# Attention scores computed per pair of query tiles, with row-tiled rotary products and a hand-ordered TensorE stream through the attention loop

A Trainium2 kernel in Tile, reviewed for correctness before it was run.

## The reference

~~~python
import math
import jax, jax.numpy as jnp
from jax import lax
import numpy as np
D_MODEL = 1024
BATCH = 1
SEQ = 1024
DEPTH = 2
GRID_W = 64
CTX_LEN = 256
N_MIXERS = 2
NORM_EPS = 1e-6
MLA_HEADS = 8
QK_NOPE = 128
QK_ROPE = 64
V_DIM = 128
Q_LORA = 256
KV_LORA = 128
MLA_WIDTH = MLA_HEADS * V_DIM
MLA_IN_WIDTH = Q_LORA + KV_LORA + QK_ROPE + MLA_WIDTH
ROPE_AXIS_DIM = QK_ROPE // 2
ROPE_THETA = 10000.0
Q_BLOCK = 128
FOURIER_WIDTH = D_MODEL
FOURIER_GROUPS = 8
FOURIER_GROUP_DIM = FOURIER_WIDTH // FOURIER_GROUPS
N_MLA_LAYERS = (DEPTH + 1) // 2
N_FOURIER_LAYERS = DEPTH // 2
ADA_STD = 0.5 * D_MODEL ** -0.5
kernel_name = "hybrid_mla_fourier_gated_prefix_dit"
def rms_norm(x, g):
    xf = x.astype(jnp.float32)
    y = xf * lax.rsqrt(jnp.mean(xf * xf, axis=-1, keepdims=True) + NORM_EPS)
    return (y * g.astype(jnp.float32)).astype(x.dtype)
def axial_rope_tables(row, col):
    inv_freq = 1.0 / (ROPE_THETA ** (jnp.arange(0, ROPE_AXIS_DIM, 2, dtype=jnp.float32) / ROPE_AXIS_DIM))
    ang_r = row.astype(jnp.float32)[:, None] * inv_freq[None, :]
    ang_c = col.astype(jnp.float32)[:, None] * inv_freq[None, :]
    return jnp.cos(ang_r), jnp.sin(ang_r), jnp.cos(ang_c), jnp.sin(ang_c)
def _rotate(t, cos, sin):
    t1, t2 = jnp.split(t, 2, axis=-1)
    return jnp.concatenate([t1 * cos - t2 * sin, t2 * cos + t1 * sin], axis=-1)
def apply_axial_rope(t, tables):
    cos_r, sin_r, cos_c, sin_c = [a.astype(t.dtype)[None, :, None, :] for a in tables]
    t_r, t_c = jnp.split(t, 2, axis=-1)
    return jnp.concatenate([_rotate(t_r, cos_r, sin_r), _rotate(t_c, cos_c, sin_c)], axis=-1)
def mla_query(c_q, g_qa, w_qup):
    b, t, _ = c_q.shape
    q = (rms_norm(c_q, g_qa) @ w_qup).reshape(b, t, MLA_HEADS, QK_NOPE + QK_ROPE)
    return q[..., :QK_NOPE], q[..., QK_NOPE:]
def mla_keyvalue(c_kv, g_kva, w_kvup):
    b, t, _ = c_kv.shape
    kv = (rms_norm(c_kv, g_kva) @ w_kvup).reshape(b, t, MLA_HEADS, QK_NOPE + V_DIM)
    return kv[..., :QK_NOPE], kv[..., QK_NOPE:]
def assemble_keys(k_nope, k_pe):
    return jnp.concatenate([k_nope, jnp.broadcast_to(k_pe, k_nope.shape[:-1] + (QK_ROPE,))], axis=-1)
def dense_attention(q, k, v):
    scale = 1.0 / math.sqrt(QK_NOPE + QK_ROPE)
    s = jnp.einsum('bqhd,bkhd->bhqk', q, k).astype(jnp.float32) * scale
    p = jax.nn.softmax(s, axis=-1).astype(v.dtype)
    return jnp.einsum('bhqk,bkhd->bqhd', p, v)
def latent_attention(q, k_lat, v_lat, k_ctx, v_ctx):
    b, t, h, dk = q.shape
    k_all = jnp.concatenate([k_ctx, k_lat], axis=1)
    v_all = jnp.concatenate([v_ctx, v_lat], axis=1)
    nb = t // Q_BLOCK
    qb = q.reshape(b, nb, Q_BLOCK, h, dk).transpose(1, 0, 2, 3, 4)
    o = lax.map(lambda qblk: dense_attention(qblk, k_all, v_all), qb)
    return o.transpose(1, 0, 2, 3, 4).reshape(b, t, h * V_DIM)
def fourier_mix(u, w_in, w_out):
    proj = u @ w_in
    z, gate = proj[..., :FOURIER_WIDTH], proj[..., FOURIER_WIDTH:]
    b, t, _ = z.shape
    zg = z.reshape(b, t, FOURIER_GROUPS, FOURIER_GROUP_DIM).astype(jnp.float32)
    y = jnp.fft.fftn(zg, axes=(1, 3), norm="ortho").real.astype(u.dtype).reshape(b, t, FOURIER_WIDTH)
    return (y * jax.nn.silu(gate)) @ w_out
def ada_params(cond_act, w, b):
    mod = cond_act @ w + b
    return jnp.split(mod, 3, axis=-1)
def setup_inputs(seed: int = 0) -> dict:
    key = jax.random.key(seed)
    ks = jax.random.split(key, 16)
    n = jax.random.normal
    f32 = jnp.float32
    return {
        "x": n(ks[0], (BATCH, SEQ, D_MODEL), f32),
        "c": n(ks[1], (BATCH, D_MODEL), f32),
        "ctx": n(ks[2], (BATCH, CTX_LEN, D_MODEL), f32),
        "c_ctx": n(ks[3], (D_MODEL,), f32),
        "norm_g": 1.0 + 0.02 * n(ks[4], (DEPTH, D_MODEL), f32),
        "w_ada": ADA_STD * n(ks[5], (DEPTH, D_MODEL, 3 * D_MODEL), f32),
        "b_ada": 0.02 * n(ks[6], (DEPTH, 3 * D_MODEL), f32),
        "mla_w_in": D_MODEL ** -0.5 * n(ks[7], (N_MLA_LAYERS, D_MODEL, MLA_IN_WIDTH), f32),
        "mla_g_qa": 1.0 + 0.02 * n(ks[8], (N_MLA_LAYERS, Q_LORA), f32),
        "mla_w_qup": Q_LORA ** -0.5 * n(ks[9], (N_MLA_LAYERS, Q_LORA, MLA_HEADS * (QK_NOPE + QK_ROPE)), f32),
        "mla_g_kva": 1.0 + 0.02 * n(ks[10], (N_MLA_LAYERS, KV_LORA), f32),
        "mla_w_kvup": KV_LORA ** -0.5 * n(ks[11], (N_MLA_LAYERS, KV_LORA, MLA_HEADS * (QK_NOPE + V_DIM)), f32),
        "mla_w_out": MLA_WIDTH ** -0.5 * n(ks[12], (N_MLA_LAYERS, MLA_WIDTH, D_MODEL), f32),
        "fno_w_in": D_MODEL ** -0.5 * n(ks[13], (N_FOURIER_LAYERS, D_MODEL, 2 * FOURIER_WIDTH), f32),
        "fno_w_out": FOURIER_WIDTH ** -0.5 * n(ks[14], (N_FOURIER_LAYERS, FOURIER_WIDTH, D_MODEL), f32),
        "final_g": 1.0 + 0.02 * n(ks[15], (D_MODEL,), f32),
    }
def reference(x, c, ctx, c_ctx, norm_g, w_ada, b_ada, mla_w_in, mla_g_qa, mla_w_qup, mla_g_kva,
              mla_w_kvup, mla_w_out, fno_w_in, fno_w_out, final_g):
    n_tok = x.shape[1]
    rows = n_tok // GRID_W
    row = jnp.repeat(jnp.arange(rows, dtype=jnp.int32), GRID_W)
    col = jnp.tile(jnp.arange(GRID_W, dtype=jnp.int32), rows)
    rope = axial_rope_tables(row, col)
    act_lat = jax.nn.silu(c)
    act_ctx = jax.nn.silu(c_ctx)
    h_lat, h_ctx = x, ctx
    kv_lo, kv_hi = Q_LORA, Q_LORA + KV_LORA
    pe_hi = kv_hi + QK_ROPE
    for i in range(DEPTH):
        mixer = i % N_MIXERS
        idx = i // N_MIXERS
        ctx_later = any(j % N_MIXERS == 0 for j in range(i + 1, DEPTH))
        sh_l, sc_l, gt_l = ada_params(act_lat, w_ada[i], b_ada[i])
        u_lat = rms_norm(h_lat, norm_g[i]) * (1.0 + sc_l[:, None, :]) + sh_l[:, None, :]
        sh_c, sc_c, gt_c = ada_params(act_ctx, w_ada[i], b_ada[i])
        if mixer == 0:
            w_in = mla_w_in[idx]
            u_ctx = rms_norm(h_ctx, norm_g[i]) * (1.0 + sc_c) + sh_c
            p_lat = u_lat @ w_in
            qn_l, qp_l = mla_query(p_lat[..., :kv_lo], mla_g_qa[idx], mla_w_qup[idx])
            kn_l, v_l = mla_keyvalue(p_lat[..., kv_lo:kv_hi], mla_g_kva[idx], mla_w_kvup[idx])
            kp_l = apply_axial_rope(p_lat[..., None, kv_hi:pe_hi], rope)
            q_l = jnp.concatenate([qn_l, apply_axial_rope(qp_l, rope)], axis=-1)
            k_l = assemble_keys(kn_l, kp_l)
            if ctx_later:
                p_ctx = u_ctx @ w_in
            else:
                p_ctx = u_ctx @ w_in[:, kv_lo:pe_hi]
                p_ctx = jnp.concatenate([jnp.zeros(p_ctx.shape[:-1] + (kv_lo,), p_ctx.dtype), p_ctx], axis=-1) if False else p_ctx
            off = 0 if not ctx_later else kv_lo
            kn_c, v_c = mla_keyvalue(p_ctx[..., off:off + KV_LORA], mla_g_kva[idx], mla_w_kvup[idx])
            k_c = assemble_keys(kn_c, p_ctx[..., None, off + KV_LORA:off + KV_LORA + QK_ROPE])
            o_lat = latent_attention(q_l, k_l, v_l, k_c, v_c)
            y_lat = (o_lat * jax.nn.silu(p_lat[..., pe_hi:])) @ mla_w_out[idx]
            if ctx_later:
                qn_c, qp_c = mla_query(p_ctx[..., :kv_lo], mla_g_qa[idx], mla_w_qup[idx])
                q_c = jnp.concatenate([qn_c, qp_c], axis=-1)
                b_, t_c = h_ctx.shape[0], h_ctx.shape[1]
                o_ctx = dense_attention(q_c, k_c, v_c).reshape(b_, t_c, MLA_WIDTH)
                y_ctx = (o_ctx * jax.nn.silu(p_ctx[..., pe_hi:])) @ mla_w_out[idx]
                h_ctx = h_ctx + gt_c * y_ctx
            h_lat = h_lat + gt_l[:, None, :] * y_lat
        else:
            y_lat = fourier_mix(u_lat, fno_w_in[idx], fno_w_out[idx])
            if ctx_later:
                u_ctx = rms_norm(h_ctx, norm_g[i]) * (1.0 + sc_c) + sh_c
                h_ctx = h_ctx + gt_c * fourier_mix(u_ctx, fno_w_in[idx], fno_w_out[idx])
            h_lat = h_lat + gt_l[:, None, :] * y_lat
    return rms_norm(h_lat, final_g)
_drawn_inputs = setup_inputs
def setup_inputs(seed=0):
    import zlib
    import numpy as np
    out = dict(_drawn_inputs(seed))
    spreads = {}
    factors = {'ctx': 8.0,
     'c_ctx': 4.702,
     'norm_g': 8.0,
     'b_ada': 4.481,
     'mla_g_qa': 8.0,
     'mla_w_qup': 3.496,
     'mla_g_kva': 8.0,
     'final_g': 2.86}
    for name, (base, spread) in spreads.items():
        noise = np.random.default_rng([zlib.crc32(name.encode()), seed]).standard_normal(out[name].shape)
        drawn = base * np.exp(spread * noise) if base else spread * noise
        out[name] = __import__('jax').numpy.asarray(drawn.astype(out[name].dtype))
    for name, factor in factors.items():
        out[name] = (out[name] * factor).astype(out[name].dtype)
    return out
~~~

## The kernel before

This version passed the check below.

Parts that the change does not touch are left out, as marked.

~~~python
import numpy as np
import concourse.bass as bass
import concourse.tile as tile
from concourse import mybir
from concourse.masks import make_identity
F32 = mybir.dt.float32
F32R = mybir.dt.float32r
F16 = mybir.dt.float16
BF16 = mybir.dt.bfloat16
AF = mybir.ActivationFunctionType
ALU = mybir.AluOpType
AX = mybir.AxisListType.X
PSUM = bass.MemoryType.PSUM
DRAM = bass.MemoryType.DRAM
P = 128
D = 1024
T = 1024
NH = 8
NC = 256
NKT = 10
EPS = 1e-6
SCALE = 192.0 ** -0.5
PS14 = 2.0 ** 14
NS5 = 32.0
LAG = 2
NB = 8
LOADS0 = (0, 1, 2, 3, 10, 8, 9, 11, 12, 13)
LOADS = ((14,), (15,), (16,), (17,), (4, 5), (6, 7), (), ())
NORM1 = {4: 4, 5: 6}
TOKENS1 = {6: (0, 1, 2), 7: (3, 4, 5, 6, 7)}
THIRDS = {0: (0, 0, 2), 3: (0, 1, 2), 5: (1, 1, 0), 6: (1, 1, 1)}
SUMS = {5: 0, 8: 1}
def f32(ap):
    return ap.bitcast(F32)
def hybrid_kernel(tc, io, out, dbg=None):
# ... lines 36 to 45 left out
    def pool(name, side=None, space=None):
# ... lines 47 to 53 left out
        cm = tc.tile_pool(**kw)
# ... lines 55 to 59 left out
    def dump(name, ap):
        if dbg and name in dbg:
            nc.sync.dma_start(dbg[name], ap)
    def mm3(ps, trips, start=True, stop=True):
        n = len(trips)
        for i, (l, r) in enumerate(trips):
            mm(ps, l, r, start=start and i == 0, stop=stop and i == n - 1)
    def hl(ah, al, bh, bl):
        return [(ah, bh), (ah, bl), (al, bh)]
    def split(hi, lo, src, eng=tt, scale=None):
        if scale is None:
            act(hi, src, AF.Copy)
# ... lines 72 to 76 left out
    pb = psp.tile([P, 8, 512], F32, name="pb")
    turn = {}
    def bank(*which):
        i = turn.get(which, 0)
        turn[which] = i + 1
        return pb[:, which[i % len(which)], :]
    def banks(n, *which):
        i = turn.get((n, which), 0)
        turn[n, which] = i + 1
# ... lines 86 to 88 left out
    h1d = drp.tile([T, D], F32, name="h1d")
    modd = drp.tile([4, D], F32, name="modd")
    wsd = drp.tile([8, P, 504], F32, name="wsd")
    zod = drp.tile([8, P, 512], F32, name="zod")
    _, pers = pool("pers", "left")
    cc = pers.tile([P, 8, 2], F32, name="cc")
    nc.sync.dma_start(cc, io["cc"])
    cols = pers.tile([P, 35], F32, name="cols")
    nc.sync.dma_start(cols, io["cols"])
    ident = pers.tile([P, P], F32, name="ident")
    make_identity(nc, ident)
    ones = pers.tile([P, P], F32, name="ones")
    nc.gpsimd.memset(ones, 1.0)
    mhalf = pers.tile([P, 4], F32, name="mhalf")
    nc.gpsimd.memset(mhalf, -0.5)
    actc = pers.tile([P, 8, 2], F32, name="actc")
# ... lines 105 to 107 left out
    b1p = pers.tile([P, 8], F32, name="b1p")
    ts(b1p, bsc0, 1.0, None, ALU.add)
    gks = pers.tile([P, 1], F32, name="gks")
    ts(gks, gkva, SCALE, None, ALU.mult)
    sc1 = pers.tile([P, 8], F32, name="sc1")
    sh1 = pers.tile([P, 8], F32, name="sh1")
    s0 = pers.tile([P, 8], F32, name="s0")
    ssx = pers.tile([P, 10], F32, name="ssx")
    dftc = pers.tile([P, P], F32, name="dftc")
    def rstd(pl, ss, n, inv):
        v = pl.tile([P, n], F32, name="rs_v", tag="rs_v", bufs=3)
        r0 = pl.tile([P, n], F32, name="rs_0", tag="rs_0", bufs=3)
        a = pl.tile([P, n], F32, name="rs_a", tag="rs_a", bufs=3)
        r = pl.tile([P, n], F32, name="rs_r", tag="rs_r", bufs=3)
# ... lines 122 to 132 left out
    wqk = wqkp.tile([P, 2, NH, P], F32, name="wqk")
    cq_cm, cqp = pool("cqp", "right")
    cqh = cqp.tile([P, 2, T], F32R, name="cqh")
    cql = cqp.tile([P, 2, T], F32R, name="cql")
    nt_cm, ntp = pool("ntp", "left")
    act32 = ntp.tile([P, 8, 32], F32, name="act32")
    nc.gpsimd.memset(act32, 0.0)
    nc.vector.tensor_copy(act32[:, :, 0:2], actc)
    fold = ntp.tile([P, 2], F32, name="fold")
# ... lines 142 to 145 left out
    def load_wada(j):
        ws_ = []
        for i in range(2):
            w = ntp.tile([P, 4, 256], F32, name="wada", tag="in", bufs=NB)
# ... lines 150 to 152 left out
    def load_x(i):
        ring = 4 <= i < 8
        xt = ntp.tile([P, D], F32, name=f"xn{i}", tag="in" if ring else f"xn{i}", bufs=NB if ring else 1)
# ... lines 156 to 163 left out
    def load_wr(j):
        wr = ntp.tile([P, 448], F32, name="wr", tag="wr", bufs=3)
# ... lines 166 to 171 left out
    uh = up.tile([P, 8, T], F32R, name="uh")
    ul = up.tile([P, 8, T], F32R, name="ul")
    ropec = up.tile([P, 8, 2, 1, 16], F32, name="ropec")
    ropes = up.tile([P, 8, 2, 1, 16], F32, name="ropes")
    wq_cm, wqp = pool("wqp", "right")
    wih = wqp.tile([P, 8, 448], F32R, name="wih")
    wil = wqp.tile([P, 8, 448], F32R, name="wil")
    def normalise(i0, i1):
        n = i1 - i0
        for i in range(i0, i1):
            jk = ntp.tile([P, 512], F32, name="t32", tag="t32", bufs=4).bitcast(BF16)
            act(jk, xn[i], AF.Square, accum_out=ssx[:, i:i + 1])
        r = rstd(ntp, ssx[:, i0:i1], n, 1.0 / D)
        for i in range(i0, i1):
            ts(xn[i], xn[i], r[:, i - i0:i - i0 + 1], None, ALU.mult)
    s2s = ntp.tile([P, 8, 2], F32, name="s2s")
    h2s = ntp.tile([P, 8, 2], F32, name="h2s")
    ada = {}
    def ada_mm(j):
        split(wih[:, j, :], wil[:, j, :], wrs[j], gtt)
        b = bank(5, 6, 7)
        for k in range(8):
            c = 32 * (k % 4)
            mm(b[c:c + 32, 0:256], act32[:, k, :], wad[j][k // 4][:, k % 4, :], start=k < 4, stop=k >= 4)
        row = ntp.tile([P, 256], F32, name="row", tag="row", bufs=2)
        act(row, b[:, 0:256], AF.Copy)
        ada[j] = b, row
    def ada_fold(j):
        b, row = ada.pop(j)
        tb = b[:, 256:260]
        for i in range(2):
            mm(tb[:, 2 * i:2 * i + 2], row[:, i * P:(i + 1) * P], fold, start=True, stop=True)
        ts(s2s[:, j, :], tb[:, 0:2], b1p[:, j:j + 1], ng[:, j:j + 1], ALU.add, ALU.mult)
        ts(h2s[:, j, :], tb[:, 2:4], bsh0[:, j:j + 1], None, ALU.add)
    def to_u(k, tiles, v, hi, lo, eng):
        n = len(tiles) * P
        b = bank(5, 6, 7)
        for i, xt in enumerate(tiles):
            nc.tensor.transpose(b[:, i * P:(i + 1) * P], xt[:, k * P:(k + 1) * P], ident)
        t32 = ntp.tile([P, 512], F32, name="t32", tag="t32", bufs=4)[:, 0:n]
        act(t32, b[:, 0:n], AF.Identity, bias=h2s[:, k, v:v + 1], scale=s2s[:, k, v:v + 1])
        nc.vector.tensor_copy(hi, t32)
        eng(lo, t32, f32(hi), ALU.subtract)
    def to_u_lat(k, bl):
        cs = slice(bl * 512, (bl + 1) * 512)
        to_u(k, [xn[i] for i in range(4 * bl, 4 * bl + 4)], 0, uh[:, k, cs], ul[:, k, cs], gtt if (k + bl) % 2 else tt)
    def p_mm(a, t, k):
        sl = slice(t * P, (t + 1) * P)
        mm3(a[:, 0:448], hl(uh[:, k, sl], ul[:, k, sl], wih[:, k, :], wil[:, k, :]), start=k == 0, stop=k == 7)
    def c_mm(k, uc):
        for t in range(2):
            sl = slice(t * P, (t + 1) * P)
            w = wih[:, k, 256:448], wil[:, k, 256:448]
            for i, (l, r) in enumerate(hl(uc[0][:, sl], uc[1][:, sl], *w)):
                mm(pb[:, 4, t * 192:t * 192 + 192], l, r, start=k + t + i == 0, stop=k == 7 and i == 2, skip_group_check=True)
    normalise(0, 2)
    normalise(2, 4)
    accs = [pb[:, t, :] for t in range(4)]
    ucs = {}
    def to_u_ctx(j):
        ucs[j] = [ntp.tile([P, NC], F32R, name=f"uc{x}", tag=f"uc{x}", bufs=2) for x in "hl"]
        to_u(j, [xn[8], xn[9]], 1, *ucs[j], tt if j % 2 else gtt)
    def p_hi(j, ts_):
        for t in ts_:
            for i, w in enumerate((wih, wil)):
                mm(accs[t][:, 0:448], uh[:, j, t * P:(t + 1) * P], w[:, j, :], start=j + i == 0, stop=False)
    def p_lo(j, ts_):
        for t in ts_:
            mm(accs[t][:, 0:448], ul[:, j, t * P:(t + 1) * P], wih[:, j, :], start=False, stop=j == 7)
    def load_wqk():
        wqT = [ntp.tile([P, 4, 256], F32, name="wqT", tag="in", bufs=NB) for _ in range(2)]
        for i in range(2):
            in_order(nc.sync.dma_start(wqT[i], io["wqT"][:, 4 * i:4 * i + 4, :]))
        wkT = ntp.tile([P, 4, 256], F32, name="wkT", tag="in", bufs=NB).rearrange("p a (b c) -> p (a b) c", c=P)
        in_order(nc.sync.dma_start(wkT, io["wkT"]))
        return wqT, wkT
    def wqk_mm(e, wqT, wkT):
        for hh in range(2):
            b = bank(5, 6, 7)
            for i in range(4):
                h = hh * 4 + i
                mm(b[:, i * P:(i + 1) * P], wqT[h // 4][:, h % 4, e * P:(e + 1) * P], wkT[:, h, :], start=True, stop=True)
            act(wqk[:, e, hh * 4:hh * 4 + 4, :], b.rearrange("p (h c) -> p h c", h=4), AF.Copy, scale=gqa[:, e:e + 1])
    order = tc.manual_schedule(engines={mybir.EngineType.PE})
    order.__enter__()
    ada_mm(0)
    ada_fold(0)
    to_u_lat(0, 0)
    normalise(8, 10)
    for j in range(8):
        for q in LOADS[j]:
            fetch(q)
        if j == 4:
            in_order(nc.sync.dma_start(ropec, io["ropec"]))
            in_order(nc.sync.dma_start(ropes, io["ropes"]))
        if j == 0:
            p_hi(j, range(4))
# ... lines 269 to 276 left out
        if j < 7:
            to_u_lat(j + 1, 0)
        c_mm(j, ucs.pop(j))
        if j == 5:
            wq = load_wqk()
            in_order(nc.sync.dma_start(dftc, io["dftc"]))
        if j in NORM1:
            normalise(NORM1[j], NORM1[j] + 2)
        for k in TOKENS1.get(j, ()):
            to_u_lat(k, 1)
    for e in range(2):
        wqk_mm(e, *wq)
    pcb = [pb[:, 4, t * 192:t * 192 + 192] for t in range(2)]
    close(nt_cm)
    _, gatep = pool("gatep", "left")
    gate = gatep.tile([P, 8, T], F32, name="gate")
    key_cm, keyp = pool("keyp", "left")
    nkh = keyp.tile([P, NC + T], F32R, name="nkh")
    nkl = keyp.tile([P, NC + T], F32R, name="nkl")
    B1 = keyp.tile([P, NC + T], F32R, name="B1")
    B2 = keyp.tile([64, NC + T], F32R, name="B2")
    n16h = keyp.tile([P, NKT, P], F16, name="n16h")
    n16l = keyp.tile([P, NKT, P], F16, name="n16l")
    qpe = keyp.tile([P, 8, 512], F32, name="qpe")
    sta_cm, sta = pool("sta", "left")
    gws = [(sta.tile([P, 8, P], F32R, name="gh0"), sta.tile([P, 8, P], F32R, name="gl0"))]
    raws = [qpe[:, 2 * i:2 * i + 2, :].rearrange("p a (k c) -> p (a k) c", c=P) for i in range(2)]
    nc.sync.dma_start(raws[0], io["wg0"][0])
    nc.sync.dma_start(raws[1], io["wg0"][1])
    split(gws[0][0], gws[0][1], raws[0], gtt)
    pt_cm, ptp = pool("ptp", "left")
    def finish_p(b, t, ctx):
        off = 0 if ctx else 256
        kt = t if ctx else t + 2
        ss = ptp.tile([P, 2], F32, name="ss2", tag="ss2", bufs=3)
        nat = ptp.tile([P, 512], F32, name="nat", tag="nat", bufs=2)
        if ctx:
            nc.vector.memset(ss[:, 0:1], 1.0)
        else:
            act(nat[:, 0:256], b[:, 0:256], AF.Square, accum_out=ss[:, 0:1])
        act(nat[:, 256:384], b[:, off:off + 128], AF.Square, accum_out=ss[:, 1:2])
        pe = b[:, off + 128:off + 192]
        if ctx:
            nc.vector.tensor_copy(nat[:, 384:512].rearrange("p (d c) -> p d c", d=2),
                                  pe.rearrange("p (d c) -> p d c", d=1).broadcast_to([P, 2, 64]))
        else:
            m = ptp.tile([P, 2, 64], F32, name="rp", tag="rp", bufs=2)
            pv = pe.rearrange("p (a b c) -> p a b c", a=2, b=2)
            m0 = m[:, 0, :].rearrange("p (a b c) -> p a b c", a=2, b=2)
            m1 = m[:, 1, :].rearrange("p (a b c) -> p a b c", a=2, b=2)
            tt(m0, pv, ropec[:, t].broadcast_to([P, 2, 2, 16]), ALU.mult)
            stt(m1[:, :, 0, :], pv[:, :, 1, :], -1.0, ropes[:, t, :, 0, :], ALU.mult, ALU.mult)
            tt(m1[:, :, 1, :], pv[:, :, 0, :], ropes[:, t, :, 0, :], ALU.mult)
            gtt(nat[:, 384:512].rearrange("p (d c) -> p d c", d=2), m[:, 0:1, :].broadcast_to([P, 2, 64]),
                m[:, 1:2, :].broadcast_to([P, 2, 64]), ALU.add)
        r = rstd(ptp, ss, 2, [(slice(0, 1), 1.0 / 256), (slice(1, 2), 1.0 / 128)])
        if not ctx:
            ts(nat[:, 0:256], b[:, 0:256], r[:, 0:1], None, ALU.mult)
        kv = nat[:, 256:384]
        ts(kv, b[:, off:off + 128], r[:, 1:2], None, ALU.mult)
        act(n16h[:, kt, :], kv, AF.Copy, scale=NS5)
        stt(n16l[:, kt, :], kv, NS5, n16h[:, kt, :], ALU.mult, ALU.subtract)
        return nat, t, ctx, kt
    def finish_p2(nat, t, ctx, kt):
        tb = bank(7, 1)
        for i in range(2 if ctx else 0, 4):
            nc.tensor.transpose(tb[:, i * P:(i + 1) * P], nat[:, i * P:(i + 1) * P], ident)
        if not ctx:
            dst = slice(t * P, (t + 1) * P)
            split(cqh[:, :, dst], cql[:, :, dst], tb[:, 0:256].rearrange("p (e c) -> p e c", e=2))
        ks = slice(kt * P, (kt + 1) * P)
        split(nkh[:, ks], nkl[:, ks], tb[:, 256:384])
        act(B1[64:128, ks], tb[64:128, 384:512], AF.Copy)
        split(B2[:, ks], B1[0:64, ks], tb[0:64, 384:512])
    fin = [(accs[t], t, False) for t in range(4)] + [(pcb[t], t, True) for t in range(2)]
    accs += [pb[:, i, :] for i in (5, 6, 0, 2)]
    fin2 = []
    def finish(n):
        for _ in range(n):
            fin2.append(finish_p(*fin.pop(0)))
    def turn_p(n):
        for _ in range(n):
            finish_p2(*fin2.pop(0))
            if fin:
                finish(1)
    finish(2)
    for t in range(4, 8):
        for k in range(8):
            p_mm(accs[t], t, k)
        fin.append((accs[t], t, False))
        turn_p(2)
    close(wq_cm)
    stb_cm, stb = pool("stb", "right")
    gws.append((stb.tile([P, 8, P], F32R, name="gh1"), stb.tile([P, 8, P], F32R, name="gl1")))
    def raw_tile():
        return stb.tile([P, 8, P], F32, name="gr", tag="gr", bufs=1)
    turns = [0, 1, "q", 2, 3, 4, 5, 6, 7]
    def gate_w0(n):
        w = gws[n % 2]
        if turns[n] != "q":
            wr = raws[1] if n == 1 else raw_tile()
            if n > 1:
                nc.sync.dma_start(wr, io["wg0"][turns[n]])
            split(*w, wr, gtt)
        else:
            wr = flat(raw_tile())
            nc.sync.dma_start(wr.rearrange("p (e n) -> p e n", e=2), io["w_qpe"])
            for e in range(2):
                cs = slice(e * 512, (e + 1) * 512)
                split(flat(w[0])[:, cs], flat(w[1])[:, cs], wr[:, cs], scale=gqa[:, e:e + 1])
    def ada_third(layer, j, qmp=None):
        a = stb.tile([P, D], F32, name="aacc", tag="aacc", bufs=2)
        nc.gpsimd.memset(a, 0.0)
        nc.sync.dma_start(a[0:1, :], io["b_ada"][layer:layer + 1, j * D:(j + 1) * D])
        for k in range(8):
            for i in range(2):
                cs = slice(i * 512, (i + 1) * 512)
                if qmp is not None and (2 * k + i) % 3 == 2:
                    w = qmp.tile([P, 512], F32, name="qm", tag="qm", bufs=2)
                else:
                    w = stb.tile([P, 512], F32, name="aw", tag="aw", bufs=4)
                nc.sync.dma_start(w, io["w_ada"][layer, k * P:(k + 1) * P, j * D + i * 512:j * D + (i + 1) * 512])
                op = stt(a[:, cs], w, actc[:, k, 0:1], a[:, cs], ALU.mult, ALU.add)
                if k == 0:
                    in_order(op)
        return a
    def mod_rows(pair):
        b = bank(1, 5, 6, 7)
        for c in range(4):
            a = thirds[pair][c // 2][:, (c % 2) * 512:(c % 2) * 512 + 512]
            mm(b[32 * c:32 * c + 32, :], ones[:, 0:32], a, start=True, stop=True)
        row = qmp.tile([P, 512], F32, name="row", tag="row", bufs=1)
        act(row, b, AF.Copy)
        nc.sync.dma_start(modd[2 * pair:2 * pair + 2, :].rearrange("a (h c) -> (a h) c", h=2), row[0:P:32, :])
    def gt_load(layer, pl):
        g = pl.tile([P, D], F32, name=f"gtb{layer}")
        nc.gpsimd.dma_start(g, modd[layer:layer + 1, :].broadcast_to([P, D]))
        return g
    def gate_chunk(n, bl):
        j = turns[n]
        b = bank(6) if bl and n == 8 else bank(3, 4, 0, 2)
        cs = slice(bl * 512, (bl + 1) * 512)
        wh, wl = gws[n % 2]
        for k in range(8):
            mm3(b, hl(wh[:, k, :], wl[:, k, :], uh[:, k, cs], ul[:, k, cs]), start=k == 0, stop=k == 7)
        act(gate[:, j, cs], b, AF.Silu)
    def q_rope(n, t):
        b = bank(1, 5, 6, 7)
        sl = slice(t * P, (t + 1) * P)
        wh, wl = (flat(w) for w in gws[n % 2])
        for e in range(2):
            cs = slice(e * 512, (e + 1) * 512)
            mm3(b, hl(cqh[:, e, sl], cql[:, e, sl], wh[:, cs], wl[:, cs]), start=e == 0, stop=e == 1)
        m = qmp.tile([P, 512], F32, name="qm", tag="qm", bufs=2)
        bv = b.rearrange("p (h a b c) -> p h a b c", h=8, a=2, b=2)
        mv = m.rearrange("p (h a b c) -> p h a b c", h=8, a=2, b=2)
        qv = qpe[:, t, :].rearrange("p (h a b c) -> p h a b c", h=8, a=2, b=2)
        C = ropec[:, t, :, 0, :].rearrange("p a (h c) -> p h a c", h=1).broadcast_to([P, 8, 2, 16])
        S = ropes[:, t, :, 0, :].rearrange("p a (h c) -> p h a c", h=1).broadcast_to([P, 8, 2, 16])
# ... lines 436 to 438 left out
        tt(mv[:, :, :, 1, :], bv[:, :, :, 0, :], S, ALU.mult)
        gtt(qpe[:, t, :], qpe[:, t, :], m, ALU.add)
    def gate_pair(n):
        for bl in range(2):
# ... lines 443 to 478 left out
    wq1 = [atq.tile([P, 2, P], F32R, name=f"wq{x}") for x in "hl"]
    q1 = [[atq.tile([P, T], F32R, name=f"q{x}0") for x in "hl"]]
    As = [atq.tile([P, T], F32R, name=f"A{i}") for i in range(2)]
    def prep_q(h, bl, b=None):
        wh, wl = wq1
        if bl == 0:
            split(wh, wl, wqk[:, :, h, :])
        qh, ql = q1[h % 2]
        cs = slice(bl * 512, (bl + 1) * 512)
        b = bank(6, 7) if b is None else b
        for e in range(2):
            mm3(b, hl(wh[:, e, :], wl[:, e, :], cqh[:, e, cs], cql[:, e, cs]), start=e == 0, stop=e == 1)
        split(qh[:, cs], ql[:, cs], b, scale=gks)
    def prep_pe(h, bl):
        cs = slice(bl * 512, (bl + 1) * 512)
        tb = bank(6, 7)
        for i in range(4):
            nc.tensor.transpose(tb[:, i * P:(i + 1) * P], qpe[:, bl * 4 + i, h * 64:h * 64 + P], ident)
        for d in range(2):
            A, src = As[(h + d) % 4], tb[64 * d:64 * d + 64, :]
            split(A[0:64, cs], A[64:128, cs], src, scale=SCALE)
    KS = [(0, 512), (512, 1024), (1024, 1280)]
    def scores(h, t):
        qh, ql = q1[h % 2]
        A1 = As[h % 4]
        s = banks(3, 0, 3).rearrange("p a b -> p (a b)")
        q = slice(t * P, (t + 1) * P)
        passes = [(qh[:, q], nkh), (qh[:, q], nkl), (ql[:, q], nkh), (A1[:, q], B1), (A1[0:64, q], B2)]
        for i, (l, r) in enumerate(passes):
            for a, z in KS:
                mm(s[:, a:z], l, r[:, a:z], start=i == 0, stop=i == 4)
        return s[:, 0:1280]
    def expo(s):
        mx = atq.tile([P, 4], F32, name="mx", tag="mx", bufs=4)
        nc.vector.tensor_reduce(mx[:, 0:1], s, axis=AX, op=ALU.max, negate=True)
        p32 = atq.tile([P, 1280], F32, name="p32", tag="p32", bufs=2)
        act(p32, s, AF.Exp, bias=mx[:, 0:1], accum_out=mx[:, 1:2])
        return mx, p32
    def quant(mx, p32, PT, half):
        nc.vector.reciprocal(mx[:, 2:3], mx[:, 1:2])
        r = mx[:, 3:4]
        ts(r, mx[:, 2:3], PS14, None, ALU.mult)
        hi = atp.tile([P, 1280], F16, name="phi", tag="phi", bufs=2)
        lo = atp.tile([P, 1280], F16, name="plo", tag="plo", bufs=2)
        act(hi, p32, AF.Copy, scale=r)
        nc.sync.dma_start_transpose(PT[0][:, half], hi)
        stt(lo, p32, r, hi, ALU.mult, ALU.subtract)
        nc.sync.dma_start_transpose(PT[1][:, half], lo)
    def pv(b, ks, PT):
        bb = b[:, 0:256].rearrange("p (a c) -> p a c", a=2)
        for k in ks:
            mm3(bb, hl(n16h[:, k, :], n16l[:, k, :], PT[0][:, :, k, :], PT[1][:, :, k, :]), start=k == 0, stop=k == NKT - 1)
    def pv_out(b, pr, O):
        c = slice((pr % 2) * 256, (pr % 2) * 256 + 256)
        split(O[0][:, c], O[1][:, c], b[:, 0:256], scale=1.0 / (PS14 * NS5))
    def values(h, bl, O):
        b = bank(6, 7)
        mm3(b, hl(wvh[:, h, :], wvl[:, h, :], O[0], O[1]))
        cs = slice(bl * 512, (bl + 1) * 512)
        tt(gate[:, h, cs], b, gate[:, h, cs], ALU.mult)
    prep_pe(0, 0)
    gate_chunk(8, 0)
    prep_q(0, 0)
    prep_pe(0, 1)
    prep_q(0, 1, bank(5))
    s = scores(0, 0)
    e = expo(s)
    gate_chunk(8, 1)
    order.__exit__(None, None, None)
    dump("gate", gate)
    dump("qpe", qpe)
    close(u_cm)
    at_cm, atp = pool("atp", "left")
    q1.append([atp.tile([P, T], F32R, name=f"q{x}1") for x in "hl"])
    As += [atp.tile([P, T], F32R, name=f"A{i}") for i in range(2, 4)]
    scr = atp.tile([P, 8], F32, name="scr")
    wvh, wvl = gws[0]
    steps = [(h, t) for h in range(NH) for t in range(8)]
    PTs, Os, PVb = {}, {}, {}
    prev = None
    wo0 = [None] * 8
    wraw = [qpe[:, 2 * i:2 * i + 2, :].rearrange("p a c -> p (a c)") for i in range(4)]
    def pv_step(i, half):
        h, pr = i // 4, i % 4
        if half == 0:
            PVb[i] = bank(6, 7)
            if pr % 2 == 0:
                Os[h, pr // 2] = [atp.tile([P, 512], F32R, name="O", tag=f"O{j}", bufs=2) for j in range(2)]
            pv(PVb[i], range(0, 5), PTs[i])
        else:
            b = PVb.pop(i)
            pv(b, range(5, 10), PTs.pop(i))
            pv_out(b, pr, Os[h, pr // 2])
            if pr % 2 == 1:
                values(h, pr // 2, Os.pop((h, pr // 2)))
    for i, (h, t) in enumerate(steps):
        if t % 2 == 0:
            PTs[i // 2] = [atp.tile([P, 2, NKT, P], F16, name="PT", tag=f"PT{j}", bufs=2) for j in range(2)]
        if i > 0:
            s = scores(h, t)
            e = expo(s)
        if prev is not None:
            quant(*prev)
        prev = (*e, PTs[i // 2], t % 2)
        if i in (1, 3):
            wvr = atp.tile([P, 4, P], F32, name="wvr", tag="wvr", bufs=1)
            hs = slice(2 * i - 2, 2 * i + 2)
            nc.gpsimd.dma_start(wvr, io["wv"][:, hs, :])
            split(wvh[:, hs, :], wvl[:, hs, :], wvr, scale=gkva)
        if i == 3:
            for n, v in ((2, sh1), (3, scr)):
                nc.gpsimd.dma_start(v, modd[n].rearrange("(k p) -> p k", p=P))
        if i == 16:
            stt(sc1, scr, 1.0, ng[:, 8:16], ALU.add, ALU.mult)
        if i // 2 >= LAG:
            pv_step(i // 2 - LAG, t % 2)
        if h + 1 < NH:
            if t in (2, 4):
                prep_q(h + 1, t // 2 - 1)
            if h % 2 and t in (3, 5):
                prep_pe(h + 1, t // 4)
        elif t == 0:
            close(cq_cm)
            close(wqk_cm)
            wo_cm, wop = pool("wop", "right")
            for k in range(3):
                wo0[k] = [(wop.tile([P, 512], F32R, name=f"wh{k}{i_}"), wop.tile([P, 512], F32R, name=f"wl{k}{i_}")) for i_ in range(2)]
            for k in range(4):
                nc.gpsimd.dma_start(wraw[k], io["w_out0"][k * P:(k + 1) * P, :])
        elif t in (2, 3, 4):
            k = t - 2
            for i_ in range(2):
                split(*wo0[k][i_], wraw[k][:, i_ * 512:(i_ + 1) * 512], gtt)
        if h == NH - 1 and t in (5, 6, 7):
            k = t - 1
            nc.gpsimd.dma_start(wraw[k % 4], io["w_out0"][k * P:(k + 1) * P, :])
    ots = [None] * 8
    def o_split(t, ks, pl, eng, bufs=4):
        if ots[t] is None:
            ots[t] = [None, None]
        sl = slice(t * P, (t + 1) * P)
        for q in range(ks.start // 4, (ks.stop + 3) // 4):
            if ots[t][q] is None:
                ots[t][q] = [pl.tile([P, 4, P], F32R, name=f"o{x}", tag=f"o{x}", bufs=bufs) for x in "hl"]
            oh, ol = ots[t][q]
            a, z = max(ks.start, 4 * q), min(ks.stop, 4 * q + 4)
            split(oh[:, a - 4 * q:z - 4 * q, :], ol[:, a - 4 * q:z - 4 * q, :], gate[:, a:z, sl], eng)
    def out_mm(t, bs, ks, wo, first, last, beside=None):
        for k in ks:
            oh, ol = (x[:, k % 4, :] for x in ots[t][k // 4])
            if beside is not None:
                beside(k)
            for i in range(2):
                wh, wl = wo[k][i]
                mm3(bs[:, i, :], hl(oh, ol, wh, wl), start=k == first, stop=k == last)
    for t in range(2):
        o_split(t, slice(0, 7), wop, gtt)
    quant(*prev)
    for i in (30, 31):
        for half in range(2):
            pv_step(i, half)
    b0 = [pb[:, 0:2, :], pb[:, 2:4, :]]
    for t in range(2):
        out_mm(t, b0[t], range(3), wo0, 0, 7)
    close(at_cm)
    close(aq_cm)
    close(sta_cm)
    wo2_cm, wo2 = pool("wo2", "right")
    for k in range(3, 8):
        wo0[k] = [(wo2.tile([P, 512], F32R, name=f"wh{k}{i_}"), wo2.tile([P, 512], F32R, name=f"wl{k}{i_}")) for i_ in range(2)]
    wraw.append(wo2.tile([P, D], F32, name="wr7"))
    nc.sync.dma_start(wraw[4], io["w_out0"][7 * P:8 * P, :])
    for k in range(3, 8):
        for i_ in range(2):
            split(*wo0[k][i_], wraw[4 if k == 7 else k % 4][:, i_ * 512:(i_ + 1) * 512], gtt if i_ else tt)
    for t in range(2):
        o_split(t, slice(7, 8), wop, gtt)
    close(key_cm)
    _, stc = pool("stc", "left")
    pcx = [stc.tile([P, 264], F32R, name=f"pcx{x}") for x in "hl"]
    gws = [(stc.tile([P, 8, P], F32R, name=f"g1h{i}"), stc.tile([P, 8, P], F32R, name=f"g1l{i}")) for i in range(2)]
    u0_cm, u0p = pool("u0p", "left")
    pairs = lambda pl, nm: [(pl.tile([P, 512], F32R, name=f"{nm}h{k}"), pl.tile([P, 512], F32R, name=f"{nm}l{k}")) for k in range(8)]
    u2 = [pairs(u0p, "u0"), None]
    xt_cm, xtp = pool("xtp", "left")
    gtb0 = gt_load(0, xtp)
    def gate_w1(j):
        wr = stc.tile([P, 8, P], F32, name="gr1", tag="gr1", bufs=1)
        nc.sync.dma_start(wr, io["wg1"][j])
        split(gws[j % 2][0], gws[j % 2][1], wr, gtt)
    def to_u2(bl, n, ks):
        for k in ks:
            b = bank(4, 5, 6, 7)
            for i in range(4):
                nc.tensor.transpose(b[:, i * P:(i + 1) * P], n[i][:, k * P:(k + 1) * P], ident)
            t32 = xtp.tile([P, 512], F32, name="t32", tag="t32", bufs=2)
            act(t32, b, AF.Identity, bias=sh1[:, k:k + 1], scale=sc1[:, k:k + 1])
            nc.vector.tensor_copy(u2[bl][k][0], t32)
            (gtt if k % 2 else tt)(u2[bl][k][1], t32, f32(u2[bl][k][0]), ALU.subtract)
    def add_residual(bs, gtb, xt, pl):
        for i in range(2):
            cs = slice(i * 512, (i + 1) * 512)
            y = pl.tile([P, 512], F32, name="yg", tag="yg", bufs=1)
            tt(y, bs[:, i, :], gtb[:, cs], ALU.mult)
            gtt(xt[:, cs], y, xt[:, cs], ALU.add)
    def load_res(t):
        xt = xtp.tile([P, D], F32, name="xt", tag="xt", bufs=6)
        nc.sync.dma_start(xt, xd[t * P:(t + 1) * P, :])
        return xt
    def residual(t, bs, xt):
        add_residual(bs, gtb0, xt, xtp)
        nc.sync.dma_start(h1d[t * P:(t + 1) * P, :], xt)
        ss = xtp.tile([P, 1], F32, name="ss", tag="ss", bufs=2)
        jk = xtp.tile([P, 512], F32, name="yg", tag="yg", bufs=1).bitcast(BF16)
        act(jk, xt, AF.Square, accum_out=ss)
        r = rstd(xtp, ss, 1, 1.0 / D)
        n = xtp.tile([P, D], F32, name="xt", tag="xt", bufs=6) if t == 7 else xt
        ts(n, xt, r, None, ALU.mult)
# ... lines 697 to 699 left out
    for k in range(3, 8):
        for t in range(2):
            out_mm(t, b0[t], (k,), wo0, 0, 7)
    for t in range(8):
        if t >= 2:
            bs = banks(2, 0, 2)
            beside = (lambda k: to_u2(0, n1[0:4], (k,))) if t == 5 else None
            out_mm(t, bs, range(8), wo0, 0, 7, beside)
        else:
            bs = b0[t]
        if t + 2 < 8:
            xts.append(load_res(t + 2))
            o_split(t + 2, slice(0, 8), wop, gtt)
        n1.append(residual(t, bs, xts[t]))
        if t == 4:
            gate_w1(0)
        if t == 5:
            gate_w1(1)
    if dbg is not None:
        dump("h1", h1d)
    close(wo2_cm)
    close(wo_cm)
    _, u1p = pool("u1p", "right")
    u2[1] = pairs(u1p, "u1")
    px = u1p.tile([65, 520], F32R, name="px")
    nc.gpsimd.memset(f32(px), 0.0)
    def gate1_mm(j, bl):
        b = bank(0, 1, 2, 3)
        wh, wl = gws[j % 2]
        for k in range(8):
            mm3(b, hl(wh[:, k, :], wl[:, k, :], *u2[bl][k]), start=k == 0, stop=k == 7)
        act(gate[:, j, bl * 512:(bl + 1) * 512], b, AF.Silu)
    for j in range(2):
        gate1_mm(j, 0)
# ... lines 734 to 736 left out
    wc = [(cbp.tile([P, 520], F32R, name=f"wch{k}"), cbp.tile([P, 520], F32R, name=f"wcl{k}")) for k in range(8)]
    ch = cbp.tile([P, 8, 512], F32R, name="ch")
    cl = cbp.tile([P, 8, 512], F32R, name="cl")
    x32 = cbp.tile([P, 8], F32, name="x32")
    xacc = cbp.tile([P, 8, 65], F32, name="xacc")
    cs_cm, csp = pool("csp", "right")
    def even_part(k):
        t32 = csp.tile([P, 512], F32, name="t32", tag="t32", bufs=1)
        tt(t32, f32(u2[1][k][0]), f32(u2[1][k][1]), ALU.add)
        z0 = csp.tile([P, 512], F32, name="z0", tag="z0", bufs=2)
        ab = csp.tile([P, 512], F32, name="ab", tag="ab", bufs=1)
        e2 = csp.tile([P, 2], F32, name="e2", tag="e2", bufs=2)
        gtt(z0, f32(u2[0][k][0]), f32(u2[0][k][1]), ALU.add)
        tt(x32[:, k:k + 1], t32[:, 0:1], t32[:, 256:257], ALU.add)
        tt(s0[:, k:k + 1], t32[:, 0:1], t32[:, 256:257], ALU.subtract)
        tt(e2[:, 0:1], z0[:, 0:1], z0[:, 256:257], ALU.add)
        tt(e2[:, 1:2], z0[:, 0:1], z0[:, 256:257], ALU.subtract)
        tt(ab, z0, t32, ALU.add)
        gtt(t32, z0, t32, ALU.subtract)
        tt(z0[:, 0:256], ab[:, 0:256], ab[:, 256:512], ALU.add)
        tt(z0[:, 256:512], ab[:, 0:256], ab[:, 256:512], ALU.subtract)
# ... lines 758 to 761 left out
        nc.sync.dma_start(zod[k], ab)
        split(ch[:, k, :], cl[:, k, :], z0, gtt)
    def channel_dft(k):
        wz = csp.tile([P, 8, P], F32, name="wz", tag="wz", bufs=2)
        nc.sync.dma_start(wz, io["wz"][k])
        b = banks(2, 4, 6).rearrange("p a b -> p (a b)")
        for g in range(8):
            mm(b[:, g * P:(g + 1) * P], wz[:, g, :], dftc, start=True, stop=True)
        bv = b.rearrange("p (g l) -> p g l", g=8)
        h_, l_ = wc[k]
# ... lines 772 to 774 left out
        sw = csp.tile([P, 8, 63], F32, name="sw", tag="sw", bufs=1)
# ... lines 776 to 804 left out
    for k in range(8):
        zo = spp.tile([P, 512], F32, name="zo", tag="zo", bufs=4)
# ... lines 807 to 824 left out
    for kt in range(8):
# ... lines 826 to 828 left out
        sw = spp.tile([P, 504], F32, name="sw", tag="sw", bufs=4)
# ... lines 830 to 834 left out
    slots = [(w1p.tile([P, 512], F32R, name=f"w1h{i}"), w1p.tile([P, 512], F32R, name=f"w1l{i}")) for i in range(8)] + ws
    ta_cm, tap = pool("tap", "right")
    psn = [(tap.tile([P, 512], F32R, name=f"psh{r}"), tap.tile([P, 512], F32R, name=f"psl{r}")) for r in range(4)]
    tab = [tap.tile([P, 2, 1028], F32R, name=f"tab{x}") for x in "hl"]
    tabx = tap.tile([65, 258], F32R, name="tabx")
# ... lines 840 to 845 left out
    def raw_wo1(n):
        if n < 6:
            wr = tap.tile([P, D], F32, name="wr1", tag="wr1", bufs=1) if n % 2 else stc.tile([P, D], F32, name="gr1", tag="gr1", bufs=1)
        else:
            wr = o1p.tile([P, D], F32, name=f"wr{n}")
# ... lines 851 to 878 left out
    a64 = dtp.tile([8, 514], F32, name="a64")
# ... lines 880 to 882 left out
    def mix(m):
# ... lines 884 to 886 left out
        Bs = dtp.tile([P, 2, 258], F32, name="Bs", tag="Bs", bufs=2)
        act(Bs[:, 0, :], Bc[:, 0, 0:258], AF.Copy)
        act(Bs[:, 1, 0:256], Bc[:, 1, 0:256], AF.Copy)
        Dm = dtp.tile([P, 512], F32, name="Dm", tag="Dm", bufs=2)
        Sm = dtp.tile([P, 512], F32, name="Sm", tag="Sm", bufs=2)
        tt(iv(Dm), Ac[:, :, 0:256], Bs[:, :, 0:256], ALU.subtract)
        tt(iv(Sm), Ac[:, :, 0:256], Bs[:, :, 0:256], ALU.add)
        sp = dtp.tile([P, 3], F32, name="sp", tag="sp", bufs=2)
# ... lines 895 to 927 left out
    def o_split1(t, m=None):
        if ots[t] is None:
            ots[t] = [o1p.tile([P, 8, P], F32R, name=f"o{x}", tag=f"o{x}", bufs=3) for x in "hl"]
# ... lines 931 to 946 left out
    fgb = fip.tile([P, D], F32, name="fgb")
    nc.gpsimd.dma_start(fgb, io["final_g"].broadcast_to([P, D]))
    def load_h(t):
        ht = fip.tile([P, D], F32, name="ht", tag="ht", bufs=4)
# ... lines 951 to 954 left out
    halves = [(0, 512), (512, 1024)]
    def out1_mm(t, ks, cols):
        oh, ol = ots[t]
        for k in ks:
# ... lines 959 to 964 left out
    for t in range(8):
# ... lines 966 to 983 left out
        ss = fip.tile([P, 4], F32, name="ssf", tag="ssf", bufs=2)
        ot = fip.tile([P, D], F32, name="ot", tag="ot", bufs=2)
        jk = fip.tile([P, 512], BF16, name="jk", tag="jk", bufs=1)
# ... lines 987 to 1038 left out
def token_order():
# ... lines 1040 to 1042 left out
    return np.concatenate([q0, q1, q3, q2])
def rope_tables(order):
    inv = 1.0 / (10000.0 ** (np.arange(0, 32, 2, dtype=np.float64) / 32))
    ang = np.stack([(order // 64)[:, None] * inv, (order % 64)[:, None] * inv], 1)
    f = lambda a: a.astype(np.float32).reshape(8, P, 2, 1, 16).transpose(1, 0, 2, 3, 4)
    return f(np.cos(ang)), f(np.sin(ang))
def layout(inputs):
    I = {k: np.asarray(v) for k, v in inputs.items()}
    order = token_order()
    A = {}
# ... lines 1053 to 1084 left out
def kernel(**inputs):
# ... lines 1086 to 1089 left out
    io = {n: nc.dram_tensor(n, a.shape, mybir.dt.from_np(a.dtype), kind="ExternalInput").ap() for n, a in arrays.items()}
    out = nc.dram_tensor("out", (T, D), F32, kind="ExternalOutput").ap()
# ... lines 1092 to 1098 left out
~~~

## The change

The rotary score product that contracts only 64 rows leaves half of the PE array idle. The change processes query tiles in pairs. It stores even tiles with their high part on partitions 0-63 and odd tiles with it on 64-127, and keeps the keys in both arrangements, so the two tiles' high-by-high products run in different row groups at once. The main loop then steps over 32 pairs instead of 64 tiles. TensorE follows program order there, with each pair's value projection delayed to the iteration after its PV product.

~~~diff
--- before.py
+++ after.py
@@ -293,9 +293,9 @@
     key_cm, keyp = pool("keyp", "left")
     nkh = keyp.tile([P, NC + T], F32R, name="nkh")
     nkl = keyp.tile([P, NC + T], F32R, name="nkl")
     B1 = keyp.tile([P, NC + T], F32R, name="B1")
-    B2 = keyp.tile([64, NC + T], F32R, name="B2")
+    B2 = keyp.tile([P, NC + T], F32R, name="B2")
     n16h = keyp.tile([P, NKT, P], F16, name="n16h")
     n16l = keyp.tile([P, NKT, P], F16, name="n16l")
     qpe = keyp.tile([P, 8, 512], F32, name="qpe")
     sta_cm, sta = pool("sta", "left")
@@ -345,10 +345,10 @@
             dst = slice(t * P, (t + 1) * P)
             split(cqh[:, :, dst], cql[:, :, dst], tb[:, 0:256].rearrange("p (e c) -> p e c", e=2))
         ks = slice(kt * P, (kt + 1) * P)
         split(nkh[:, ks], nkl[:, ks], tb[:, 256:384])
-        act(B1[64:128, ks], tb[64:128, 384:512], AF.Copy)
-        split(B2[:, ks], B1[0:64, ks], tb[0:64, 384:512])
+        split(B1[64:128, ks], B2[64:128, ks], tb[64:128, 384:512])
+        split(B2[0:64, ks], B1[0:64, ks], tb[0:64, 384:512])
     fin = [(accs[t], t, False) for t in range(4)] + [(pcb[t], t, True) for t in range(2)]
     accs += [pb[:, i, :] for i in (5, 6, 0, 2)]
     fin2 = []
     def finish(n):
@@ -493,22 +493,30 @@
         cs = slice(bl * 512, (bl + 1) * 512)
         tb = bank(6, 7)
         for i in range(4):
             nc.tensor.transpose(tb[:, i * P:(i + 1) * P], qpe[:, bl * 4 + i, h * 64:h * 64 + P], ident)
+        pairs = lambda v, e: v.rearrange("p (a e c) -> p a e c", e=2, c=P)[:, :, e, :]
         for d in range(2):
             A, src = As[(h + d) % 4], tb[64 * d:64 * d + 64, :]
-            split(A[0:64, cs], A[64:128, cs], src, scale=SCALE)
+            for e in range(2):
+                top, low = (pairs(A[64 * x:64 * x + 64, cs], e) for x in range(2))
+                split(*((low, top) if e else (top, low)), pairs(src, e), scale=SCALE)
     KS = [(0, 512), (512, 1024), (1024, 1280)]
-    def scores(h, t):
+    def scores(h, pr):
         qh, ql = q1[h % 2]
         A1 = As[h % 4]
-        s = banks(3, 0, 3).rearrange("p a b -> p (a b)")
-        q = slice(t * P, (t + 1) * P)
-        passes = [(qh[:, q], nkh), (qh[:, q], nkl), (ql[:, q], nkh), (A1[:, q], B1), (A1[0:64, q], B2)]
-        for i, (l, r) in enumerate(passes):
-            for a, z in KS:
-                mm(s[:, a:z], l, r[:, a:z], start=i == 0, stop=i == 4)
-        return s[:, 0:1280]
+        s = [pb[:, 3 * e:3 * e + 3, :].rearrange("p a b -> p (a b)") for e in range(2)]
+        q = [slice((2 * pr + e) * P, (2 * pr + e + 1) * P) for e in range(2)]
+        for e in range(2):
+            passes = [(qh, nkh), (qh, nkl), (ql, nkh), (A1, B2 if e else B1)]
+            for i, (l, r) in enumerate(passes):
+                for a, z in KS:
+                    mm(s[e][:, a:z], l[:, q[e]], r[:, a:z], start=i == 0, stop=False)
+        for a, z in KS:
+            for e in range(2):
+                x = slice(64 * e, 64 * e + 64)
+                mm(s[e][:, a:z], A1[x, q[e]], (B1 if e else B2)[x, a:z], start=False, stop=True)
+        return [v[:, 0:1280] for v in s]
     def expo(s):
         mx = atq.tile([P, 4], F32, name="mx", tag="mx", bufs=4)
         nc.vector.tensor_reduce(mx[:, 0:1], s, axis=AX, op=ALU.max, negate=True)
         p32 = atq.tile([P, 1280], F32, name="p32", tag="p32", bufs=2)
@@ -540,10 +548,10 @@
     gate_chunk(8, 0)
     prep_q(0, 0)
     prep_pe(0, 1)
     prep_q(0, 1, bank(5))
-    s = scores(0, 0)
-    e = expo(s)
+    ss = scores(0, 0)
+    es = [expo(s) for s in ss]
     gate_chunk(8, 1)
     order.__exit__(None, None, None)
     dump("gate", gate)
     dump("qpe", qpe)
@@ -552,67 +560,65 @@
     q1.append([atp.tile([P, T], F32R, name=f"q{x}1") for x in "hl"])
     As += [atp.tile([P, T], F32R, name=f"A{i}") for i in range(2, 4)]
     scr = atp.tile([P, 8], F32, name="scr")
     wvh, wvl = gws[0]
-    steps = [(h, t) for h in range(NH) for t in range(8)]
     PTs, Os, PVb = {}, {}, {}
-    prev = None
     wo0 = [None] * 8
     wraw = [qpe[:, 2 * i:2 * i + 2, :].rearrange("p a c -> p (a c)") for i in range(4)]
-    def pv_step(i, half):
+    def pv_step(i):
         h, pr = i // 4, i % 4
-        if half == 0:
-            PVb[i] = bank(6, 7)
-            if pr % 2 == 0:
-                Os[h, pr // 2] = [atp.tile([P, 512], F32R, name="O", tag=f"O{j}", bufs=2) for j in range(2)]
-            pv(PVb[i], range(0, 5), PTs[i])
-        else:
-            b = PVb.pop(i)
-            pv(b, range(5, 10), PTs.pop(i))
-            pv_out(b, pr, Os[h, pr // 2])
-            if pr % 2 == 1:
-                values(h, pr // 2, Os.pop((h, pr // 2)))
-    for i, (h, t) in enumerate(steps):
-        if t % 2 == 0:
-            PTs[i // 2] = [atp.tile([P, 2, NKT, P], F16, name="PT", tag=f"PT{j}", bufs=2) for j in range(2)]
+        b = bank(6, 7)
+        if pr % 2 == 0:
+            Os[h, pr // 2] = [atp.tile([P, 512], F32R, name="O", tag=f"O{j}", bufs=2) for j in range(2)]
+        pv(b, range(10), PTs.pop(i))
+        pv_out(b, pr, Os[h, pr // 2])
+    def values_step(i):
+        h, pr = i // 4, i % 4
+        if pr % 2 == 1:
+            values(h, pr // 2, Os.pop((h, pr // 2)))
+    order = tc.manual_schedule(engines={mybir.EngineType.PE})
+    order.__enter__()
+    for i in range(4 * NH):
+        h, pr = i // 4, i % 4
+        PTs[i] = [atp.tile([P, 2, NKT, P], F16, name="PT", tag=f"PT{j}", bufs=2) for j in range(2)]
         if i > 0:
-            s = scores(h, t)
-            e = expo(s)
-        if prev is not None:
-            quant(*prev)
-        prev = (*e, PTs[i // 2], t % 2)
-        if i in (1, 3):
+            ss = scores(h, pr)
+            es = [expo(s) for s in ss]
+        for e in range(2):
+            quant(*es[e], PTs[i], e)
+        if i in (0, 1):
             wvr = atp.tile([P, 4, P], F32, name="wvr", tag="wvr", bufs=1)
-            hs = slice(2 * i - 2, 2 * i + 2)
+            hs = slice(4 * i, 4 * i + 4)
             nc.gpsimd.dma_start(wvr, io["wv"][:, hs, :])
             split(wvh[:, hs, :], wvl[:, hs, :], wvr, scale=gkva)
-        if i == 3:
+        if i == 1:
             for n, v in ((2, sh1), (3, scr)):
                 nc.gpsimd.dma_start(v, modd[n].rearrange("(k p) -> p k", p=P))
-        if i == 16:
+        if i == 8:
             stt(sc1, scr, 1.0, ng[:, 8:16], ALU.add, ALU.mult)
-        if i // 2 >= LAG:
-            pv_step(i // 2 - LAG, t % 2)
+        if i > LAG:
+            values_step(i - LAG - 1)
         if h + 1 < NH:
-            if t in (2, 4):
-                prep_q(h + 1, t // 2 - 1)
-            if h % 2 and t in (3, 5):
-                prep_pe(h + 1, t // 4)
-        elif t == 0:
+            if pr in (1, 2):
+                prep_q(h + 1, pr - 1)
+                if h % 2:
+                    prep_pe(h + 1, pr - 1)
+        elif pr == 0:
             close(cq_cm)
             close(wqk_cm)
             wo_cm, wop = pool("wop", "right")
             for k in range(3):
                 wo0[k] = [(wop.tile([P, 512], F32R, name=f"wh{k}{i_}"), wop.tile([P, 512], F32R, name=f"wl{k}{i_}")) for i_ in range(2)]
             for k in range(4):
                 nc.gpsimd.dma_start(wraw[k], io["w_out0"][k * P:(k + 1) * P, :])
-        elif t in (2, 3, 4):
-            k = t - 2
-            for i_ in range(2):
-                split(*wo0[k][i_], wraw[k][:, i_ * 512:(i_ + 1) * 512], gtt)
-        if h == NH - 1 and t in (5, 6, 7):
-            k = t - 1
-            nc.gpsimd.dma_start(wraw[k % 4], io["w_out0"][k * P:(k + 1) * P, :])
+        else:
+            for k in ((0,), (1, 2), ())[pr - 1]:
+                for i_ in range(2):
+                    split(*wo0[k][i_], wraw[k][:, i_ * 512:(i_ + 1) * 512], gtt)
+            for k in ((), (4,), (5, 6))[pr - 1]:
+                nc.gpsimd.dma_start(wraw[k % 4], io["w_out0"][k * P:(k + 1) * P, :])
+        if i >= LAG:
+            pv_step(i - LAG)
     ots = [None] * 8
     def o_split(t, ks, pl, eng, bufs=4):
         if ots[t] is None:
             ots[t] = [None, None]
@@ -632,12 +638,13 @@
                 wh, wl = wo[k][i]
                 mm3(bs[:, i, :], hl(oh, ol, wh, wl), start=k == first, stop=k == last)
     for t in range(2):
         o_split(t, slice(0, 7), wop, gtt)
-    quant(*prev)
+    values_step(29)
     for i in (30, 31):
-        for half in range(2):
-            pv_step(i, half)
+        pv_step(i)
+    values_step(31)
+    order.__exit__(None, None, None)
     b0 = [pb[:, 0:2, :], pb[:, 2:4, :]]
     for t in range(2):
         out_mm(t, b0[t], range(3), wo0, 0, 7)
     close(at_cm)
~~~

## The check

The check is the build for the chip, then a run in the instruction-level simulator with its race detector on. The run must end, and the outputs must be finite and agree with the reference within bounds. The ways it can end:

A. it passes
B. a data race: two accesses to the same memory (SBUF, PSUM or DRAM) that nothing orders, a PSUM bank conflict among them
C. a semaphore race: a wait that different increments can meet, or an increment or clear that is not ordered with a wait and can change what the wait sees
D. deadlock or hang: instructions wait on each other for ever, whether the build finds the cycle, the simulator stops, or the run times out
E. NaN or inf turns up in an output or on the way
F. wrong values: finite, but they differ from the reference by more than the check allows
G. a read of memory that was never written or still holds another tile's data, or an access out of bounds
H. the build refuses the kernel: no space, an operand or instruction that the hardware rules do not allow, or a check of the builder such as low-precision accumulation
I. the chip stops the program with an error

## The review, before the run

**Rotary algebra.** `B1` is [lo; hi] and `B2` is now [hi; lo]. Both halves are valid because `nat[:, 384:512]` holds the rotary key twice.
- Even tiles have A=[hi; lo]. `A1·B1` gives hi·lo + lo·hi, and `A1[0:64]·B2[0:64]` gives hi·hi.
- Odd tiles have A=[lo; hi]. `A1·B2` gives lo·hi + hi·lo, and `A1[64:128]·B1[64:128]` gives hi·hi.

Every term appears once. The parity agrees: column tile 4·bl+2a+e in `pairs` has parity e, and `scores` reads tile 2·pr+e.

**Initialisation and shapes.** `finish_p2` writes `B2[64:128, ks]` for all ten key tiles, context included. `B2` already reserved its bytes on all partitions, so SBUF use does not grow. The local `pairs` lambda does not clash with the later one of that name. Its slices are [64,2,128] for source and both destinations.

**Row-tiled matmuls.** Both operands start at partition 64, a legal row position. Each concurrent pair writes banks 0/3, 1/4 or 2/5. Two row tiles therefore never write one bank together, which the Trainium skill's PSUM page forbids. Each bank holds a single accumulation group: start on the first pass, stop on the 64-row product.

**PSUM reuse.** Scores own banks 0-5; `prep_q`, `prep_pe`, `pv` and `values` rotate over 6 and 7. Before the loop, `prep_q(0, 1, bank(5))` shares bank 5 with the first odd tile, and `gate_chunk(8, 1)` is on 6. All are slices of the one tile `pb`, so Tile orders the reuse. ACT and DVE reading one bank in a `split` sequence already occurred in `finish_p2`.

**Mixed start partitions.** In `prep_pe` the odd case reads PSUM at 0 or 64 and SBUF at 64, and writes at 0. Only one input is in SBUF, and the old d=1 case already mixed starts this way.

**Slots under fixed PE order.** This is the main deadlock suspicion. PE order in iteration i is scores(i), values(i-3), preps, pv(i-2).
- `PT` has two slots, so the transposes of pair i wait for pv(i-2), which the code emits later. pv(i-2) needs only PT(i-2), whose slot was freed by pv(i-4).
- scores(i) needs the exponentials of i-1. Those need the `p32` slots of i-2, released by quant(i-2).
- quant(i-2) needs `phi`/`plo` slots released by the transposes of i-3, which wait for pv(i-5).
- Every edge reaches PE work earlier in the order. No chain from pv(i-2) returns to quant(i).
- `O` group n needs group n-2 freed by values(2n-3), in iteration 2n; pv(2n) comes in iteration 2n+2.

**Loop bookkeeping.** The loop issues pv 0-29 and values_step 0-28. The tail issues values 29, pv 30, pv 31 and values 31; values_step(30) would do nothing. Each odd pair gets one projection. `wv` halves load at i=0 and 1, before the first projection at i=4. WAR tracking protects `wvh` against `gate_chunk(8, 1)`. `sc1` still forms at pair 8.

**Head transitions.** `prep_q` writes the other parity of `q1`. `prep_pe` for heads 2, 4 and 6 targets `As` pairs whose earlier heads have finished. `cq` and `wqk` close at pair 28, after their last use at pair 26. In `wraw`, raw block 4 replaces block 0 after its split, and 5 and 6 replace 1 and 2 one iteration after theirs. `o_split` reads only heads 0-6 there, and head 6 finished in iteration 30.

**Numerics.** The products are the same with the same rounding of the high parts; only the accumulation order differs.

**Least trust.** `mm(s[e][:, a:z], A1[x, q[e]], ...)` at x=64:128 is a float32r matmul at a nonzero row position, and the shown code has no earlier example. It depends on the builder inferring the row position. `ada_mm` shows that output column positions need no extra argument, so this is likely accepted. The second `manual_schedule` region is the next doubtful place, but the slot chains above close.

A 0.81, B 0.04, C 0.01, D 0.05, E 0.01, F 0.03, G 0.01, H 0.03, I 0.01

Forecast: A.

## The result

The version passed the check. It also gave the right result on a Trainium2 chip.

## Which parts matter

Each of these was run through the same check:

- the change without its part at lines 497 to 510 (from `for d in range(2):`) of the kernel before: was refused by the build ("AssertionError: matmul contraction dimension (K) mismatch: lhsT has 64, rhs has 128 /   line 1092, in kernel: hybrid_kernel(tc, io, out) /   line 544, in hybrid_kernel: ss = scores(0, 0)")

## Why

The version passed the check and gave the right result on a Trainium2 chip. What follows explains that by reading the code; slips marked "not run" have no run behind them.

**Rotary terms.** Keys are stored as `B1` = [lo; hi] and `B2` = [hi; lo]. `split(B1[64:128, ks], B2[64:128, ks], tb[64:128, 384:512])` now fills the lower half of both. Even query tiles are [hi; lo] and odd tiles [lo; hi], because `prep_pe` swaps the destinations with `(low, top) if e else (top, low)`.
- The 128-row pass uses `B2 if e else B1`, so it gives only the two cross terms.
- The 64-row pass uses `B1 if e else B2` at rows `x`, so it gives hi·hi once.

Leaving `B1` in the full pass for odd tiles would add hi·hi a second time, along with lo·lo, and drop the cross terms. The values would be finite but wrong (not run).

**The run with a part left out.** With the old `prep_pe` and `scores`, the build stopped at `ss = scores(0, 0)` with "lhsT has 64, rhs has 128". The old pass `(A1[0:64, q], B2)` took all of `B2`, which is now `P` rows tall. This shows that a 64-row pass over the taller `B2` needs a row slice of it. It stops at a shape, so it says nothing about parity or values.

**PSUM banks.** Tile e of a pair writes banks 3e to 3e+2. The two neighbouring 64-row matmuls therefore write banks 0 and 3, 1 and 4, or 2 and 5. The Trainium skill, "PSUM — Partial Sum Buffer", says that different row tiles must not write one bank at the same time. Giving both tiles of a pair the same three banks would have broken that rule and mixed two accumulation groups (not run). Each bank holds one group, opened by `start=i == 0` and closed by the 64-row `stop=True`.

**Reuse of banks.** Every pair now takes all six score banks, so scores(i) waits for the exponentials of pair i-1. All banks are slices of the single tile `pb`, so Tile orders this reuse. In the loop the other products rotate over `bank(6, 7)`.

**Slots under fixed TensorE order.** In iteration i the order is scores(i), values(i-3), the preparations, then pv(i-2). The main slot chain runs as follows:
- scores(i) needs the exponentials of pair i-1, which reuse the `p32` slots of pair i-2.
- Those are released by quant(i-2), which reuses the `phi` and `plo` slots of pair i-3.
- Those are released by the transposes of pair i-3, which need the `PT` slot that pv(i-5) releases.

pv(i-5) is issued in iteration i-3, so the chain points backwards. By this chain alone, a `LAG` of 5 would place pv(i-5) in iteration i, after scores(i), and close a cycle (not run).

**Delayed projection.** The loop issues pv 0 to 29 and `values_step` 0 to 28. The tail adds `values_step(29)`, pv 30 and 31, and `values_step(31)`. Omitting the first of these would leave half of head 7's gate unmultiplied (not run).

**Not settled.** No timing is shown, so whether the two 64-row products really overlap is open. The body of `mm` and part of `split` are left out, so the shown code does not say how the row position is set; the pass shows only that it was accepted and gave right values.

## On a chip

The chip result is given and is right, so the 64-row matmuls at partition 64 work there on the run made. A simulator pass alone would not show whether the two row groups overlap or what that saves. Nothing shown here says whether it would expose a bank shared by row tiles, which the Trainium skill, "PSUM — Partial Sum Buffer", describes as a hardware error or silently wrong sums.

## The review in hindsight

The forecast was right, and two steps decided it. The first wrote out the rotary products for each parity: "`A1·B2` gives lo·hi + hi·lo, and `A1[64:128]·B1[64:128]` gives hi·hi." That checked storage, key arrangement and row slice together. The second walked the slot chain under the fixed TensorE order and ended at "which wait for pv(i-5)", which the code emits earlier.

The place given the least trust, the float32r matmul at rows 64 to 127, was accepted by the build and computed correctly. The review rested there on an analogy with the column positions in `ada_mm`, and rightly kept some doubt, since the shown code had no earlier use of a nonzero row position.

One small gap is real. The slot tracing never mentions `mx`, which has `bufs=4` and is now taken twice per pair. Pair i reuses the slots of pair i-2, which are free once quant(i-2) has read its scale. That release is already part of the traced chain, so the conclusion stands.

## What to carry to other kernels

When hi and lo parts are stored in alternating order, write out every product for each parity and check that each wanted term appears exactly once and no other appears. When a tile grows in the partition dimension, look at every matmul that takes it unsliced: here a leftover 64-row operand against the 128-row tile was refused by the build. When matmuls are placed in different row groups, check that those which can run at the same time write different PSUM banks. When an engine's order is fixed by hand, follow each slot chain back until it reaches work issued earlier on that engine.
